# A change to a kernel

A Trainium2 kernel in Tile. Each change is traced through the code before it is run; then its result is given, and at the end why.

## The inputs

From the reference program:

~~~python
D_MODEL = 2048
BATCH = 1
SEQ = 512
DEPTH = 1
CHUNK = 64
D_MIX = D_MODEL
D_HGRN = D_MIX // 2
HGRN_HEAD_DIM = 128
HGRN_HEADS = D_HGRN // HGRN_HEAD_DIM
D_SSM = D_MIX - D_HGRN
SSM_HEAD_DIM = 64
SSM_HEADS = D_SSM // SSM_HEAD_DIM
SSM_GROUPS = 4
SSM_HPG = SSM_HEADS // SSM_GROUPS
SSM_STATE = 128
SSM_CONV = 4
SSM_CONV_DIM = D_SSM + 2 * SSM_GROUPS * SSM_STATE
D_IN_PROJ = 4 * D_HGRN + D_SSM + SSM_CONV_DIM + SSM_HEADS
D_FF = 5632
FFN_CONV = 3
N_MOD = 6
EPS = 1e-6
DT_MIN = 1e-3
DT_MAX = 1e-1
A_MIN = 1.0
A_MAX = 16.0
kernel_name = 'hybrid_hgrn2_ssd_convffn_adaln'
_first_inputs = setup_inputs
_narrow_inputs = setup_inputs
~~~

The reference program's inputs, by name, type and shape:

~~~text
x: float32 [1, 512, 2048]
c: float32 [1, 2048]
w_mod: float32 [1, 2048, 12288]
b_mod: float32 [1, 12288]
norm1_w: float32 [1, 2048]
w_in: float32 [1, 2048, 7184]
hgrn_lb: float32 [2, 1024]
hgrn_gnorm_w: float32 [1, 1024]
ssd_conv_w: float32 [1, 4, 2048]
ssd_conv_b: float32 [1, 2048]
ssd_dt_bias: float32 [1, 16]
ssd_a_log: float32 [1, 16]
ssd_d: float32 [1, 16]
ssd_norm_w: float32 [1, 1024]
w_out: float32 [1, 2048, 2048]
norm2_w: float32 [1, 2048]
ffn_w_up: float32 [1, 2048, 11264]
ffn_conv_w: float32 [1, 3, 11264]
ffn_conv_b: float32 [1, 11264]
ffn_w_down: float32 [1, 5632, 2048]
final_norm_w: float32 [2048]
~~~

## The kernel

This version passes the check below. Parts that the changes do not touch are left out, as marked.

~~~python
from contextlib import ExitStack
import concourse.bass as bass
from concourse import mybir
from concourse._compat import with_exitstack
from concourse.masks import make_identity
F32 = mybir.dt.float32
F32R = mybir.dt.float32r
I8 = mybir.dt.int8
AF = mybir.ActivationFunctionType
ALU = mybir.AluOpType
PSUM = bass.MemoryType.PSUM
P = 128
S = 512
NT = S // P
D = 2048
KT = D // P
DH = 1024
HEADS = 8
GROUPS = 4
HPG = 4
HD = 64
DFF = 5632
NF = DFF // P
EPS = 1e-6
C_Q, C_F, C_V, C_G, C_Z, C_X, C_B, C_C, C_DT = 0, 1024, 2048, 3072, 4096, 5120, 6144, 6656, 7168
SEGMENTS = ((0, 0, 2), (1, 0, 2), (2, 0, 4), (1, 2, 6), (0, 2, 8), (2, 4, 10), (1, 6, 12), (None, 0, 16),
            (2, 10, 16), (0, 8, 16), (1, 12, 16))
LEVELS = (1, 2, 4, 8, 16, 32, 64)
@with_exitstack
def hybrid_block_kernel(
    ctx: ExitStack,
    tc,
    x, c, w_mod, b_mod, norm1_w, w_in, hgrn_lb, hgrn_gnorm_w, ssd_conv_w, ssd_conv_b,
    ssd_dt_bias, ssd_a_log, ssd_d, ssd_norm_w, w_out, norm2_w, ffn_w_up, ffn_conv_w,
    ffn_conv_b, ffn_w_down, final_norm_w, out,
):
    nc = tc.nc
    xd = x.rearrange("b s d -> (b s) d")
    outd = out.rearrange("b s d -> (b s) d")
    wmod, win, wout, wup, wdn = w_mod[0], w_in[0], w_out[0], ffn_w_up[0], ffn_w_down[0]
    cst = ctx.enter_context(tc.tile_pool(name="cst", bufs=1))
    big = ctx.enter_context(tc.tile_pool(name="big", bufs=15))
    wst = ctx.enter_context(tc.tile_pool(name="wst", bufs=5))
    modp = ctx.enter_context(tc.tile_pool(name="modp", bufs=2))
    tmp = ctx.enter_context(tc.tile_pool(name="tmp", bufs=9))
    sml = ctx.enter_context(tc.tile_pool(name="sml", bufs=3))
    psa = ctx.enter_context(tc.tile_pool(name="psa", bufs=6, space=PSUM))
    psm = ctx.enter_context(tc.tile_pool(name="psm", bufs=2, space=PSUM))
    uid = [0]
    def nm(s):
        uid[0] += 1
        return f"{s}_{uid[0]}"
    def E(dtype=F32, name="e", tag="e"):
        return big.tile([P, 2048], dtype, tag=tag, name=nm(name), bufs={"e": 13, "y": 2, "a": 2}[tag])
    def T(name="t", dtype=F32):
        return tmp.tile([P, 512], dtype, tag="t", name=nm(name))
    def ACC(name="acc"):
        return psa.tile([P, 512], F32, tag="acc", name=nm(name))
    def MIS(name="mis"):
        return psm.tile([P, 512], F32, tag="mis", name=nm(name))
    def SM(cols, name="s"):
        return sml.tile([P, cols], F32, tag=f"s{cols}", name=nm(name))
    def CT(shape, name, dtype=F32):
        return cst.tile(shape, dtype, tag=name, name=name)
    V, A, G, PE = nc.vector, nc.scalar, nc.gpsimd, nc.tensor
    def bc(ap, shape):
        return ap.unsqueeze(len(ap.shape)).broadcast_to(shape)
    ident = CT([P, P], "ident")
    make_identity(nc, ident)
    ones = CT([P, P], "ones")
    V.memset(ones, 1.0)
    tri = CT([P, P], "tri")
    G.affine_select(out=tri, in_=ones, pattern=[[1, P]], base=0, channel_multiplier=-1,
                    compare_op=ALU.is_ge, fill=0.0)
    tri64 = CT([P, P], "tri64")
    V.tensor_copy(out=tri64, in_=tri)
    V.memset(tri64[0:64, 64:128], 0.0)
    suf = CT([P, P], "suf")
# ... lines 79 to 82 left out
    V.tensor_copy(out=l1m[0:64, 0:64], in_=suf[0:64, 0:64])
    V.tensor_scalar(out=l1m[64:128, 64:128], in0=tri[64:128, 64:128], scalar1=-1.0, scalar2=None, op0=ALU.mult)
    expo = CT([P, 32], "expo")
    V.memset(expo, -0.5)
    def vec_rows(parts, name, q=nc.gpsimd):
        rows = T(name + "r")
        r = 0
        for ap, k in parts:
            q.dma_start(out=rows[r:r + k, 0:P], in_=ap)
            r += k
        return rows, r, name
    def vec_t(rows, n, name):
        ps = MIS()
        PE.transpose(out=ps[:, 0:n], in_=rows[0:n, 0:P], identity=ident[0:n, 0:n])
        t = CT([P, n], name)
        V.tensor_copy(out=t, in_=ps[:, 0:n])
        return t
    def r1(ap):
        return ap.rearrange("o (r p) -> (o r) p", p=P)
    def r2(ap):
        return ap.rearrange("o w (r p) -> (o w r) p", p=P)
    rows_c = vec_rows([(r1(c), KT)], "cT", nc.sync)
    cT = vec_t(*rows_c)
    csig = SM(KT)
    A.activation(out=csig, in_=cT, func=AF.Sigmoid)
    V.tensor_tensor(out=cT, in0=cT, in1=csig, op=ALU.mult)
    def wchunk(dram, k0, nk, pieces):
        raw = wst.tile([P, 2, 512], F32, tag="raw", name=nm("raw"))
        hi = wst.tile([P, 2, 512], F32R, tag="hi", name=nm("whi"), bufs=2)
        lo = wst.tile([P, 2, 512], F32R, tag="lo", name=nm("wlo"), bufs=2)
        o = w = 0
        parts = []
        for c0, n in pieces:
            nc.sync.dma_start(
                out=raw[:, 0:nk, o:o + n],
                in_=dram[k0 * P:(k0 + nk) * P, c0:c0 + n].rearrange("(k p) n -> p k n", p=P))
            if n < P:
                shp = [P, nk, HD // n, n]
                parts.append((hi[:, 0:nk, o:o + HD].rearrange("p k (r n) -> p k r n", n=n),
                              hi[:, 0:nk, o + HD:o + P].rearrange("p k (r n) -> p k r n", n=n),
                              raw[:, 0:nk, o:o + n].unsqueeze(2).broadcast_to(shp)))
            else:
                w = o + n
            o += n
        if w:
            parts.insert(0, (hi[:, 0:nk, 0:w], lo[:, 0:nk, 0:w], raw[:, 0:nk, 0:w]))
        with tc.high_priority(offset=600):
            for h_, l_, r_ in parts:
                A.copy(out=h_, in_=r_)
                V.tensor_tensor(out=l_, in0=r_, in1=h_.bitcast(F32), op=ALU.subtract)
        return hi, lo
    def mm3(ps, lh, ll, rh, rl, first, last):
        PE.matmul(out=ps, lhsT=lh, rhs=rh, start=first, stop=False)
        PE.matmul(out=ps, lhsT=lh, rhs=rl, start=False, stop=False)
        PE.matmul(out=ps, lhsT=ll, rhs=rh, start=False, stop=last)
    modT = CT([P, 64], "modT")
    MCOL = {0: 0, 1: 16, 3: 32, 4: 48}
    def mod_unit(part, j4):
        acc = modp.tile([P, 512], F32, tag="macc", name=nm("macc"))
        c0 = part * D + j4 * 512
        for q in range(8):
            m = wst.tile([P, 2, 512], F32, tag="raw", name=nm("m"))
            nc.sync.dma_start(out=m, in_=wmod[q * 256:(q + 1) * 256, c0:c0 + 512].rearrange("(k p) n -> p k n", p=P))
            for k in range(2):
                kt = 2 * q + k
                if kt == 0:
                    V.tensor_scalar(out=acc, in0=m[:, k, :], scalar1=cT[:, kt:kt + 1], scalar2=None, op0=ALU.mult)
                else:
                    V.scalar_tensor_tensor(out=acc, in0=m[:, k, :], scalar=cT[:, kt:kt + 1], in1=acc,
                                           op0=ALU.mult, op1=ALU.add)
            if q < 7:
                yield
        ps = MIS()
        if part in (2, 5):
            PE.matmul(out=ps, lhsT=ones, rhs=acc, start=True, stop=True)
            g = gates[part][:, j4 * 512:(j4 + 1) * 512]
            V.tensor_tensor(out=g, in0=g, in1=ps, op=ALU.add)
        else:
            for i in range(4):
                PE.matmul(out=ps[:, i:i + 1], lhsT=acc[:, i * P:(i + 1) * P], rhs=ones[:, 0:1], start=True, stop=True)
            k = 4 * j4
            o = MCOL[part] + k
            V.tensor_tensor(out=modT[:, o:o + 4], in0=ps[:, 0:4], in1=bT[:, part * 16 + k:part * 16 + k + 4],
                            op=ALU.add)
            if part == 4:
                V.scalar_tensor_tensor(out=modT[:, o:o + 4], in0=modT[:, o:o + 4], scalar=1.0, in1=n2T[:, k:k + 4],
                                       op0=ALU.add, op1=ALU.mult)
        yield
    bg = []
    rate, credit = [0], [0]
    def tick(n=None):
        credit[0] += rate[0] if n is None else n
        while credit[0] >= 1:
            credit[0] -= 1
            while bg:
                if next(bg[0], "end") == "end":
                    bg.pop(0)
                else:
                    break
    def mod_pair(j2):
        acc = modp.tile([P, 512], F32, tag="macc", name=nm("macc"))
        for q in range(8):
            m = wst.tile([P, 2, 512], F32, tag="raw", name=nm("m"))
# ... lines 186 to 208 left out
    gates = {}
    def gate_tile(part):
        g = E(name="gate", tag="a")
        nc.scalar.dma_start(out=g, in_=b_mod[0, part * D:(part + 1) * D].partition_broadcast(P))
        gates[part] = g
    def rstd_of(ssq, n, width):
        ms = SM(n, "ms")
        V.tensor_scalar(out=ms, in0=ssq, scalar1=1.0 / width, scalar2=EPS, op0=ALU.mult, op1=ALU.add)
        r = SM(n, "rstd")
        G.tensor_tensor(out=r, in0=ms, in1=expo[:, 0:n], op=ALU.pow)
        return r
    def rstd_bcast(rs):
        ps = MIS()
        for t in range(NT):
            PE.matmul(out=ps[:, t * P:(t + 1) * P], lhsT=rs[:, t:t + 1].broadcast_to([P, P]), rhs=ident,
                      start=True, stop=True)
        return ps
    def transposed_one(src, dst, k0, t, evac, ps, n=4):
        for j in range(n):
            PE.transpose(out=ps[:, j * P:(j + 1) * P], in_=src[:, (k0 + j) * P:(k0 + j + 1) * P], identity=ident)
        o = dst.rearrange("p (j s) -> p j s", j=4)[:, k0 % 4:k0 % 4 + n, t * P:(t + 1) * P]
        i = ps[:, 0:n * P].rearrange("p (j s) -> p j s", j=n)
        if evac % 2:
            A.copy(out=o, in_=i)
        else:
            V.tensor_copy(out=o, in_=i)
    def modulate(src, kt, rb, a, sh, hi, lo):
        t = T("hm")
        V.scalar_tensor_tensor(out=t, in0=src, scalar=a, in1=rb, op0=ALU.mult, op1=ALU.mult)
        A.activation(out=hi, in_=t, func=AF.Identity, bias=sh)
        V.scalar_tensor_tensor(out=lo, in0=t, scalar=sh, in1=hi.bitcast(F32), op0=ALU.add, op1=ALU.subtract)
    xs_ = [E(name="x") for _ in range(NT)]
    xT = [E(name="xT", tag="a" if q == 3 else "e") for q in range(4)]
    def x_load(t):
        nc.sync.dma_start(out=xs_[t], in_=xd[t * P:(t + 1) * P, :])
    xr = {}
    def x_rstd(t):
        ssq = SM(1, "ssq")
        A.activation(out=xbc[t].rearrange("p b s -> p (b s)"), in_=xs_[t], func=AF.Square, accum_out=ssq)
        ms = SM(1, "ms")
        xr[t] = r = SM(1, "rstd")
        A.activation(out=ms, in_=ssq, func=AF.Copy, scale=1.0 / D, bias=EPS)
        G.tensor_tensor(out=r, in0=ms, in1=expo[:, 0:1], op=ALU.pow)
    def x_norm(t):
        A.activation(out=xs_[t], in_=xs_[t], func=AF.Copy, scale=xr[t])
        for q in range(4):
            transposed_one(xs_[t], xT[q], 4 * q, t, q < 3, ACC())
# ... lines 256 to 258 left out
    def h_slot(kt):
        q, j = divmod(kt, 4)
        if j == 0:
            htiles[q] = (E(F32R, "hhi"), E(F32R, "hlo"))
        hi, lo = htiles[q]
        hhi[kt], hlo[kt] = hi[:, j * 512:(j + 1) * 512], lo[:, j * 512:(j + 1) * 512]
    def make_h1(kt):
        h_slot(kt)
        src = xT[kt // 4][:, (kt % 4) * 512:(kt % 4 + 1) * 512]
        t = T("hm")
        A.activation(out=t, in_=src, func=AF.Identity, scale=modT[:, 16 + kt:17 + kt], bias=modT[:, kt:kt + 1])
        A.copy(out=hhi[kt], in_=t)
        V.tensor_tensor(out=hlo[kt], in0=t, in1=hhi[kt].bitcast(F32), op=ALU.subtract)
    def make_h2(kt, src, rb):
        h_slot(kt)
        modulate(src, kt, rb, modT[:, 48 + kt:49 + kt], modT[:, 32 + kt:33 + kt], hhi[kt], hlo[kt])
    ytile = []
    def yv(t):
        return ytile[t // 2].rearrange("p (t f) -> p t f", t=2)[:, t % 2, :]
    xbc = {}
    def ssd_block(ps, g, which):
        ch = {0: 2 * g, 1: 2 * g + 1, 2: 8 + g, 3: 12 + g}[which]
        y = T("cy")
        A.activation(out=y, in_=ps, func=AF.Identity, scale=cwT[:, 48 + ch:49 + ch], bias=cbT[:, ch:ch + 1])
        for k in (1, 2, 3):
            V.scalar_tensor_tensor(out=y[:, k:], in0=ps[:, :S - k], scalar=cwT[:, (3 - k) * 16 + ch:(3 - k) * 16 + ch + 1],
                                   in1=y[:, k:], op0=ALU.mult, op1=ALU.add)
        A.activation(out=xbc[g][:, which, :], in_=y, func=AF.Silu)
    drm = ctx.enter_context(tc.tile_pool(name="drm", bufs=1, space=bass.MemoryType.DRAM))
    acrow = drm.tile([64, P], F32, tag="acrow", name="acrow")
# ... lines 289 to 291 left out
    e3 = CT([P, 3, 64], "e3")
    def ssd_dt(src):
        pt = MIS()
        for t in range(NT):
            PE.transpose(out=pt[:, t * P:(t + 1) * P], in_=src[:, t * P:(t + 1) * P], identity=ident)
        xb, e, z, z2, p = (T(s_)[:, 0:64] for s_ in ("xb", "en", "zz", "z2", "pp"))
        def c4(t_):
            return t_.rearrange("p (c h) -> p c h", c=4)
        V.tensor_tensor(out=c4(xb), in0=c4(pt)[:, :, 0:16], in1=dtb.unsqueeze(1).broadcast_to([P, 4, 16]), op=ALU.add)
        V.tensor_tensor(out=c4(xb), in0=c4(pt)[:, :, 64:80], in1=c4(xb), op=ALU.add)
        V.scalar_tensor_tensor(out=e, in0=xb, scalar=-1.0, in1=xb, op0=ALU.mult, op1=ALU.min)
        A.activation(out=e, in_=e, func=AF.Exp)
        V.tensor_scalar(out=z, in0=e, scalar1=2.0, scalar2=None, op0=ALU.add)
        V.reciprocal(out=z, in_=z)
        V.tensor_tensor(out=z, in0=z, in1=e, op=ALU.mult)
        V.tensor_tensor(out=z2, in0=z, in1=z, op=ALU.mult)
        V.tensor_scalar(out=p, in0=z2, scalar1=1.0 / 19, scalar2=None, op0=ALU.mult)
        for k in (17, 15, 13, 11, 9, 7, 5, 3):
            V.scalar_tensor_tensor(out=p, in0=p, scalar=1.0 / k, in1=z2, op0=ALU.add, op1=ALU.mult)
        V.scalar_tensor_tensor(out=p, in0=p, scalar=1.0, in1=z, op0=ALU.add, op1=ALU.mult)
        V.tensor_scalar(out=xb, in0=xb, scalar1=0.0, scalar2=None, op0=ALU.max)
        V.scalar_tensor_tensor(out=dtt, in0=p, scalar=2.0, in1=xb, op0=ALU.mult, op1=ALU.add)
        V.tensor_tensor(out=c4(dta), in0=c4(dtt), in1=an.unsqueeze(1).broadcast_to([P, 4, 16]), op=ALU.mult)
        pc = MIS()
        for i, m in enumerate((tri, suf, ones, tri64, l1m)):
            PE.matmul(out=pc[:, i * 64:(i + 1) * 64], lhsT=m, rhs=dta, start=True, stop=True)
        A.activation(out=e3.rearrange("p a b -> p (a b)"), in_=pc[:, 0:192], func=AF.Exp)
        V.tensor_scalar(out=negb[:, :, :, 0].rearrange("p h c -> p c h"),
                        in0=pc[:, 192:256].rearrange("p (c h) -> p c h", h=16),
                        scalar1=-1.0, scalar2=None, op0=ALU.mult)
        V.tensor_copy(out=negb[:, :, :, 1].rearrange("p h c -> p c h"),
                      in_=pc[:, 256:320].rearrange("p (c h) -> p c h", h=16))
        pr = MIS()
        PE.matmul(out=pr[0:64, 0:P], lhsT=dta, rhs=tri64, start=True, stop=True)
        ar = T("acr")
        V.tensor_copy(out=ar[0:64, 0:P], in_=pr[0:64, 0:P])
        nc.gpsimd.dma_start(out=acrow, in_=ar[0:64, 0:P])
    def ssd_mix(g):
# ... lines 330 to 333 left out
        dt3 = dtt.rearrange("p (c h) -> p c h", h=16)
        hs = slice(4 * g, 4 * g + 4)
        if not ytile:
            ytile.extend([E(name="y", tag="y"), E(name="y", tag="y")])
        ea = E(name="xdt", tag="a")
        xdt = ea[:, 0:1024].rearrange("p (c f) -> p c f", c=4)
        xdec = ea[:, 1024:2048].rearrange("p (c f) -> p c f", c=4)
        def ycols(cp):
            return ytile[cp].rearrange("p (t f) -> p t f", t=2)[:, :, g * 256:(g + 1) * 256]
        def h4(ap):
            return ap.rearrange("p c (h f) -> p c h f", h=4)
        ps = MIS()
        for t in range(NT):
            PE.matmul(out=ps[:, t * P:(t + 1) * P], lhsT=xb[:, 2, t * P:(t + 1) * P],
                      rhs=xb[:, 3, t * P:(t + 1) * P], start=True, stop=True)
            yield 0
        cbm = T("cbm")
        V.tensor_tensor(out=cbm.rearrange("p (c t) -> p c t", c=4), in0=ps.rearrange("p (c t) -> p c t", c=4),
                        in1=tri.unsqueeze(1).broadcast_to([P, 4, P]), op=ALU.mult)
        mt = {}
        def decay(h):
            hh = 4 * g + h
            m = mt[h] = T("mm")
            nc.gpsimd.dma_start(out=m.rearrange("p (c t) -> p c t", c=4),
                                in_=acrow.rearrange("(c h) t -> h c t", h=16)[hh].partition_broadcast(P))
            m8 = m.rearrange("p (a t) -> p a t", a=8)
            V.tensor_tensor(out=m8, in0=m8, in1=bc(negb[:, hh, :, :].rearrange("p c b -> p (c b)"), [P, 8, 64]),
                            op=ALU.add)
            V.tensor_scalar(out=m, in0=m, scalar1=0.0, scalar2=None, op0=ALU.min)
            A.activation(out=m, in_=m, func=AF.Exp)
            V.tensor_tensor(out=m, in0=m, in1=cbm, op=ALU.mult)
        decay(0)
        for cp in range(2):
            ps = MIS()
            for cc in range(2):
                for b in range(2):
                    t = 2 * cp + cc
                    PE.transpose(out=ps[:, cc * 256 + b * P:cc * 256 + (b + 1) * P], in_=xb[:, b, t * P:(t + 1) * P],
                                 identity=ident)
                    yield 0
            xv = ps.rearrange("p (c h f) -> p c h f", c=2, h=4)
            shp = [P, 2, 4, HD]
            c2 = slice(2 * cp, 2 * cp + 2)
            V.tensor_tensor(out=h4(xdt[:, c2, :]), in0=xv, in1=bc(dt3[:, c2, hs], shp), op=ALU.mult)
            V.tensor_tensor(out=h4(ycols(cp)), in0=xv,
                            in1=bc(dskip[:, hs].unsqueeze(1).broadcast_to([P, 2, 4]), shp), op=ALU.mult)
            V.tensor_tensor(out=h4(xdec[:, c2, :]), in0=h4(xdt[:, c2, :]), in1=bc(dec[:, c2, hs], shp), op=ALU.mult)
        bt = xb[:, 2, :].rearrange("p (c n) -> p c n", c=4)
        ps = MIS()
        for t in range(NT):
            PE.transpose(out=ps[:, t * P:(t + 1) * P], in_=xb[:, 2, t * P:(t + 1) * P], identity=ident)
            yield 0
        A.copy(out=bt, in_=ps.rearrange("p (c f) -> p c f", c=4))
        yield 3
        hst = []
        pst = None
        for cch in range(3):
            if cch % 2 == 0:
                pst = MIS()
            pc = pst[:, (cch % 2) * 256:(cch % 2 + 1) * 256]
            PE.matmul(out=pc, lhsT=bt[:, cch, :], rhs=xdec[:, cch, :], start=True, stop=True)
            yield 0
            hn = xb[:, cch // 2, (cch % 2) * 256:(cch % 2 + 1) * 256]
            if cch == 0:
                V.tensor_copy(out=hn, in_=pc)
            else:
                V.tensor_tensor(out=hn.rearrange("p (h f) -> p h f", h=4), in0=hst[-1].rearrange("p (h f) -> p h f", h=4),
                                in1=bc(cdb[:, cch, hs], [P, 4, HD]), op=ALU.mult)
                V.tensor_tensor(out=hn, in0=hn, in1=pc, op=ALU.add)
            hst.append(hn)
        for h in range(4):
            if h < 3:
                decay(h + 1)
            ps = MIS()
            for cch in range(4):
                PE.matmul(out=ps[:, cch * HD:(cch + 1) * HD], lhsT=mt[h][:, cch * P:(cch + 1) * P],
                          rhs=xdt[:, cch, h * HD:(h + 1) * HD], start=True, stop=True)
                yield 0
            for cp in range(2):
                yh = ycols(cp)[:, :, h * HD:(h + 1) * HD]
                V.tensor_tensor(out=yh, in0=yh, in1=ps[:, cp * 128:(cp + 1) * 128].rearrange("p (t f) -> p t f", t=2),
                                op=ALU.add)
            if h < 3:
                ps = MIS()
                cch = h + 1
                PE.matmul(out=ps[:, 0:256], lhsT=xb[:, 3, cch * P:(cch + 1) * P], rhs=hst[h], start=True, stop=True)
                t = T("yo")[:, 0:256]
                V.tensor_tensor(out=t.rearrange("p (h f) -> p h f", h=4),
                                in0=ps[:, 0:256].rearrange("p (h f) -> p h f", h=4),
                                in1=bc(eac[:, cch, hs], [P, 4, HD]), op=ALU.mult)
                yo = yv(cch)[:, g * 256:(g + 1) * 256]
                V.tensor_tensor(out=yo, in0=yo, in1=t, op=ALU.add)
                yield 0
    otile = []
    vtiles = {}
    orstd = CT([P, 8, 4], "orstd")
    def ov(t):
        return otile[t // 2].rearrange("p (t f) -> p t f", t=2)[:, t % 2, :]
    def hgrn_f(ps, h, f, k):
        A.activation(out=f, in_=ps, func=AF.Sigmoid)
        V.tensor_scalar(out=f, in0=f, scalar1=omlT[:, h:h + 1], scalar2=lbT[:, h:h + 1], op0=ALU.mult, op1=ALU.add)
        A.activation(out=k, in_=ps, func=AF.Sigmoid, scale=-1.0)
        V.tensor_scalar(out=k, in0=k, scalar1=omlT[:, h:h + 1], scalar2=None, op0=ALU.mult)
    def hgrn_q(ps):
        q = T("q")
        A.activation(out=q, in_=ps, func=AF.Sigmoid)
        V.tensor_tensor(out=q, in0=q, in1=ps, op=ALU.mult)
        return q
    def hgrn_mix(h, f, k, q):
        vt = vtiles[h // 4].rearrange("p (c n) -> p c n", c=4)[:, :, (h % 4) * P:(h % 4 + 1) * P]
        ps = MIS()
        for cch in range(4):
            sl = slice(cch * P, (cch + 1) * P)
            PE.matmul(out=ps[:, sl], lhsT=k[:, sl], rhs=q[:, sl], start=True, stop=True)
            yield 0
        att = T("att")
        V.tensor_tensor(out=att.rearrange("p (c t) -> p c t", c=4), in0=ps.rearrange("p (c t) -> p c t", c=4),
                        in1=ident.unsqueeze(1).broadcast_to([P, 4, P]), op=ALU.mult)
        V.tensor_tensor(out=q, in0=q, in1=f, op=ALU.mult)
        yield 2
        tcur = f
        for lv in LEVELS:
            nb = S // (2 * lv)
            ps = MIS()
            npc = P // (2 * lv)
            qv = q.rearrange("p (b two j) -> p b two j", two=2, j=lv)
            kv = k.rearrange("p (b two j) -> p b two j", two=2, j=lv)
            for cch in range(4):
                PE.matmul(out=ps[:, cch * 64:(cch + 1) * 64], lhsT=k[:, cch * P:(cch + 1) * P],
                          rhs=qv[:, cch * npc:(cch + 1) * npc, 1, :], start=True, stop=True)
                if cch < 3:
                    yield 0
            tv = tcur.rearrange("p (b two) -> p b two", two=2)
            V.tensor_tensor(out=qv[:, :, 1, :], in0=qv[:, :, 1, :], in1=bc(tv[:, :, 0], [P, nb, lv]), op=ALU.mult)
# ... lines 468 to 472 left out
            tcur = tv[:, :, 0]
            yield 2
        kt_ = T("Kt")[:, 0:3 * P]
        ps = MIS()
        for cch in range(3):
            PE.transpose(out=ps[:, cch * P:(cch + 1) * P], in_=k[:, cch * P:(cch + 1) * P], identity=ident)
            yield 0
        A.copy(out=kt_, in_=ps[:, 0:3 * P])
        yield 1
        ps = MIS()
        for cch in range(3):
            sl = slice(cch * P, (cch + 1) * P)
            PE.matmul(out=ps[:, sl], lhsT=kt_[:, sl], rhs=vt[:, cch, :], start=True, stop=True)
            yield 0
        st = T("st")
        V.tensor_copy(out=st[:, 0:P], in_=ps[:, 0:P])
        for cch in (1, 2):
            V.scalar_tensor_tensor(out=st[:, cch * P:(cch + 1) * P], in0=st[:, (cch - 1) * P:cch * P],
                                   scalar=tcur[:, cch:cch + 1], in1=ps[:, cch * P:(cch + 1) * P],
                                   op0=ALU.mult, op1=ALU.add)
        po = MIS()
        for cch in range(4):
            sl = slice(cch * P, (cch + 1) * P)
            PE.matmul(out=po[:, sl], lhsT=att[:, sl], rhs=vt[:, cch, :], start=True, stop=(cch == 0))
            yield 0
            if cch > 0:
                PE.matmul(out=po[:, sl], lhsT=q[:, sl], rhs=st[:, (cch - 1) * P:cch * P], start=False, stop=True)
                yield 0
        if not otile:
            otile.extend([E(name="o"), E(name="o")])
        for cp in range(2):
            A.copy(out=otile[cp].rearrange("p (t f) -> p t f", t=2)[:, :, h * P:(h + 1) * P],
                   in_=po[:, cp * 256:(cp + 1) * 256].rearrange("p (t f) -> p t f", t=2))
        sq = SM(4, "osq")
        for cch in range(4):
            junk = SM(P, "junk")
            A.activation(out=junk, in_=ov(cch)[:, h * P:(h + 1) * P], func=AF.Square, accum_out=sq[:, cch:cch + 1])
        r = rstd_of(sq, 4, P)
        V.tensor_copy(out=orstd[:, h, :], in_=r)
    active, waiting = [], []
    def small(n=1):
        for g_ in active:
            g_[1] -= 1
        for _ in range(n):
            while len(active) < 2 and waiting:
                active.append([waiting.pop(0), 0])
            for g_ in active:
                if g_[1] <= 0:
                    active.remove(g_)
                    w = next(g_[0], None)
                    if w is not None:
                        g_[1] = w
                        active.append(g_)
                    break
    def drain():
        while active or waiting:
            small()
    def feat_group(pieces, blocks, chunk_src=win, kts=range(0, KT, 2), accs=None, span=(0, KT)):
        accs = accs or [ACC() for _ in blocks]
        for k0 in kts:
            hi, lo = wchunk(chunk_src, k0, 2, pieces)
            tick()
            for kk in range(2):
                kt = k0 + kk
                for a_, b_ in zip(accs, blocks):
                    lh, ll = hi[:, kk, b_], lo[:, kk, b_]
                    if pieces[0][1] < P:
                        PE.matmul(out=a_, lhsT=lh, rhs=hhi[kt], start=kt == span[0], stop=False)
                        PE.matmul(out=a_, lhsT=lh, rhs=hlo[kt], start=False, stop=kt == span[1] - 1)
                    else:
                        mm3(a_, lh, ll, hhi[kt], hlo[kt], kt == span[0], kt == span[1] - 1)
                    small()
        return accs
    def tok_group(dram, c0, lhi, llo, order, w=512, before=None):
        accs = [ACC()[:, 0:w] for _ in range(NT)]
        n = len(order)
        for i in range(0, n, 2):
            if before:
                before(order[i])
            hi, lo = wchunk(dram, order[i], 2, [(c0, w)])
            tick()
            for kk in range(2):
                kt = order[i] + kk
                for t in range(NT):
                    ts = slice(t * P, (t + 1) * P)
                    mm3(accs[t], lhi[kt][:, ts], llo[kt][:, ts], hi[:, kk, 0:w], lo[:, kk, 0:w],
                        i + kk == 0, i + kk == n - 1)
                    small()
        return accs
    def bl(i):
        return slice(i * P, (i + 1) * P)
    lmask = {}
    def level_masks():
        one8 = tmp.tile([P, 256], I8, tag="t", name="one8")
        V.memset(one8, 1)
        for h in LEVELS:
            nb = P // (2 * h)
            m = CT([P, 256], f"lm{h}", I8)
            G.affine_select(out=m, in_=one8, pattern=[[0, 4], [-2 * h, nb], [0, h]], base=0,
                            channel_multiplier=1, compare_op=ALU.is_ge, fill=0.0)
            G.affine_select(out=m, in_=m, pattern=[[0, 4], [2 * h, nb], [0, h]], base=h - 1,
                            channel_multiplier=-1, compare_op=ALU.is_ge, fill=0.0)
            lmask[h] = m
    sets = {
        0: [([(C_X, 256), (C_B, P), (C_C, P)], [(0, 0), (0, 1), (0, 2), (0, 3)]),
            ([(C_X + 256, 256)], [(1, 0), (1, 1)])],
        1: [([(C_X + 512, 256), (C_B + 2 * P, P), (C_C + 2 * P, P)], [(2, 0), (2, 1), (2, 2), (2, 3)]),
            ([(C_B + P, P), (C_C + P, P)], [(1, 2), (1, 3)])],
        2: [([(C_X + 768, 256), (C_B + 3 * P, P), (C_C + 3 * P, P)], [(3, 0), (3, 1), (3, 2), (3, 3)]),
            ([(C_DT, 16)], [None])],
    }
    for g in range(4):
# ... lines 585 to 588 left out
    def advance(p, q=8):
        while steps and steps[0] <= (p, q):
            next(gens[steps.pop(0)[0]], None)
    for t in range(NT):
        x_load(t)
    rows_1 = vec_rows([(r1(b_mod), 96), (r1(norm1_w), 16), (r1(norm2_w), 16)], "p1", nc.sync)
    for t in range(NT):
        x_rstd(t)
        x_norm(t)
# ... lines 598 to 606 left out
    def v_group(grp):
        accs = tok_group(win, C_V + 512 * grp, hhi, hlo, list(range(KT)), before=lambda kt: advance(*divmod(9 + 2 * kt + 45, 9)) if not grp else None)
        vt = E(name="v")
        vtiles[grp] = vt
        for t in range(NT):
            A.copy(out=vt[:, t * 512:(t + 1) * 512], in_=accs[t])
    for st, k0, k1 in SEGMENTS:
        if k0 == 2 and st == 1:
            p2 = vec_t(*rows_2)
            gnT, snT, cwT, cbT = p2[:, 0:8], p2[:, 8:16], p2[:, 16:80], p2[:, 80:96]
            lb0, lb1 = p2[:, 96:104], p2[:, 104:112]
            lmx = SM(8)
            V.tensor_tensor(out=lmx, in0=lb0, in1=lb1, op=ALU.max)
            lbT, omlT = CT([P, 8], "lbT"), CT([P, 8], "omlT")
            le0, le1 = SM(8), SM(8)
            V.tensor_tensor(out=le0, in0=lb0, in1=lmx, op=ALU.subtract)
            V.tensor_tensor(out=le1, in0=lb1, in1=lmx, op=ALU.subtract)
            A.activation(out=le0, in_=le0, func=AF.Exp)
            A.activation(out=le1, in_=le1, func=AF.Exp)
            V.tensor_tensor(out=le1, in0=le1, in1=le0, op=ALU.add)
            V.reciprocal(out=le1, in_=le1)
            V.tensor_tensor(out=lbT, in0=le0, in1=le1, op=ALU.mult)
            V.tensor_scalar(out=omlT, in0=lbT, scalar1=-1.0, scalar2=1.0, op0=ALU.mult, op1=ALU.add)
            rows_h = T("ph")[:, 0:48]
            for i, ap in enumerate((ssd_dt_bias, ssd_a_log, ssd_d)):
                nc.gpsimd.dma_start(out=rows_h[:, 16 * i:16 * i + 16], in_=ap[0].partition_broadcast(P))
            dtb, an, dskip = (CT([P, 16], s_) for s_ in ("dtb", "an", "dskip"))
            V.tensor_copy(out=dtb, in_=rows_h[:, 0:16])
            V.tensor_copy(out=dskip, in_=rows_h[:, 32:48])
            A.activation(out=an, in_=rows_h[:, 16:32], func=AF.Exp)
            V.tensor_scalar(out=an, in0=an, scalar1=-1.0, scalar2=None, op0=ALU.mult)
        if st is None:
            v_group(0)
            continue
        accs = [[ACC() for _ in b] for _, b in sets[st]]
        for ka in range(k0, k1, 2):
            advance(ka // 2)
            for (pieces, blocks), ac in zip(sets[st], accs):
                feat_group(pieces, [bl(i) for i in range(len(blocks))], kts=[ka], accs=ac, span=(k0, k1))
            n_piece += 1
            tgt = n_piece * 7 // 2
            advance(*divmod(9 + tgt, 9))
        for (_, blocks), ac in zip(sets[st], accs):
            for b_, a_ in zip(blocks, ac):
                src, d_ = (a_, dtraw) if b_ is None else (a_, xbc[b_[0]][:, b_[1], :])
                if st not in seen:
                    A.copy(out=d_, in_=src)
                else:
                    V.tensor_tensor(out=d_, in0=d_, in1=src, op=ALU.add)
                if k1 == KT and b_ is not None:
                    ssd_block(d_, *b_)
        if k1 == KT and st == 2:
            ssd_dt(dtraw)
        seen.add(st)
    for g in (0, 3, 2, 1):
        waiting.append(ssd_mix(g))
    v_group(1)
    bg.extend(mod_unit(4, j) for j in range(4))
    for pr in range(4):
        h0 = 2 * pr
        rate[0] = 0.5
        accs = feat_group([(C_F + P * h0, 256), (C_Q + P * h0, 256)], [bl(i) for i in range(4)])
        fkt = E(name="FK", tag="a").rearrange("p (a s) -> p a s", a=4)
        for i in range(2):
            f_, k_ = fkt[:, 2 * i, :], fkt[:, 2 * i + 1, :]
            hgrn_f(accs[i], h0 + i, f_, k_)
            waiting.append(hgrn_mix(h0 + i, f_, k_, hgrn_q(accs[2 + i])))
    gate_tile(2)
    bg.extend([mod_unit(2, j) for j in range(4)] + [mod_unit(3, j) for j in range(4)])
    rate[0] = 1.5
    for j in range(2):
        accs = tok_group(win, C_Z + 512 * j, hhi, hlo, list(range(KT)))
        ysq = SM(8, "ysq")
        for t in range(NT):
            sg = T("zs")
            A.activation(out=sg, in_=accs[t], func=AF.Silu)
            yo = yv(t)[:, j * 512:(j + 1) * 512]
            V.tensor_tensor(out=yo, in0=yo, in1=sg, op=ALU.mult)
            for i in range(2):
                A.activation(out=sg[:, 0:256], in_=yo[:, i * 256:(i + 1) * 256], func=AF.Square,
                             accum_out=ysq[:, 2 * t + i:2 * t + i + 1])
        r = rstd_of(ysq, 8, 256)
        for t in range(NT):
            yo = yv(t)[:, j * 512:(j + 1) * 512]
            for i in range(2):
                V.tensor_scalar(out=yo[:, i * 256:(i + 1) * 256], in0=yo[:, i * 256:(i + 1) * 256],
                                scalar1=r[:, 2 * t + i:2 * t + i + 1], scalar2=None, op0=ALU.mult)
    mhi, mlo = [None] * KT, [None] * KT
    mt_ = {}
    def make_mix(kt):
        q, j = divmod(kt, 4)
        if q not in mt_:
            mt_[q] = (E(F32R, "mhi"), E(F32R, "mlo"))
        hi, lo = mt_[q][0][:, j * 512:(j + 1) * 512], mt_[q][1][:, j * 512:(j + 1) * 512]
        mhi[kt], mlo[kt] = hi, lo
        src, col, w = (ov, kt, gnT[:, kt:kt + 1]) if kt < 8 else (yv, kt - 8, snT[:, kt - 8:kt - 7])
        ps = MIS()
        for t in range(NT):
            PE.transpose(out=ps[:, t * P:(t + 1) * P], in_=src(t)[:, col * P:(col + 1) * P], identity=ident)
        A.activation(out=hi, in_=ps, func=AF.Copy, scale=w)
        V.scalar_tensor_tensor(out=lo, in0=ps, scalar=w, in1=hi.bitcast(F32), op0=ALU.mult, op1=ALU.subtract)
    for j in range(2):
        accs = tok_group(win, C_G + 512 * j, hhi, hlo, list(range(KT)))
        if j:
            drain()
        for kt in range(8 + 4 * j, 12 + 4 * j):
            make_mix(kt)
        for t in range(NT):
            sg = T("gs")
            A.activation(out=sg, in_=accs[t], func=AF.Silu)
            for i in range(4):
                h = 4 * j + i
                o = ov(t)[:, h * P:(h + 1) * P]
                V.scalar_tensor_tensor(out=o, in0=o, scalar=orstd[:, h, t:t + 1], in1=sg[:, i * P:(i + 1) * P],
                                       op0=ALU.mult, op1=ALU.mult)
    order = list(range(8, 16)) + list(range(0, 8))
    for kt in range(8):
        make_mix(kt)
    x1 = []
    for t in range(NT):
        x1t = E(name="x1")
        nc.sync.dma_start(out=x1t, in_=xd[t * P:(t + 1) * P, :])
        x1.append(x1t)
    x1T = []
    ssq2 = CT([P, 4, 5], "ssq2")
    for q in range(4):
        x1T.append(E(name="x1T", tag=("y", "y", "a", "e")[q]))
    for n, (c0, w) in enumerate(((0, 512), (512, 512), (1024, 512), (1536, 256), (1792, 256))):
        accs = tok_group(wout, c0, mhi, mlo, order, w)
        cs = slice(c0, c0 + w)
        with tc.high_priority(offset=2000 if n == 4 else 0):
            for t in range(NT):
                m = T("g1")[:, 0:w]
                V.tensor_tensor(out=m, in0=accs[t], in1=gates[2][:, cs], op=ALU.mult)
                V.tensor_tensor(out=x1[t][:, cs], in0=x1[t][:, cs], in1=m, op=ALU.add)
                A.activation(out=m, in_=x1[t][:, cs], func=AF.Square, accum_out=ssq2[:, t, n:n + 1])
                transposed_one(x1[t], x1T[c0 // 512], c0 // P, t, t if n < 4 else 1, MIS(), w // P)
    tick(99)
    with tc.high_priority(offset=2000):
        ssqs = SM(4, "ssq")
        V.tensor_reduce(out=ssqs, in_=ssq2, op=ALU.add, axis=mybir.AxisListType.X)
        rb = rstd_bcast(rstd_of(ssqs, 4, D))
    for kt in range(KT):
        make_h2(kt, x1T[kt // 4][:, (kt % 4) * 512:(kt % 4 + 1) * 512], rb)
    fcw = CT([P, 3 * 2 * NF], "fcw")
    fcb = CT([P, 2 * NF], "fcb")
    fw = r2(ffn_conv_w)
    for i in range(3):
        rows = T("fr")
        nc.scalar.dma_start(out=rows[0:2 * NF, 0:P], in_=fw[i * 2 * NF:(i + 1) * 2 * NF, :])
        ps = MIS()
        PE.transpose(out=ps[:, 0:2 * NF], in_=rows[0:2 * NF, 0:P], identity=ident[0:2 * NF, 0:2 * NF])
        V.tensor_copy(out=fcw[:, i * 2 * NF:(i + 1) * 2 * NF], in_=ps[:, 0:2 * NF])
    rows = T("fr")
    nc.scalar.dma_start(out=rows[0:2 * NF, 0:P], in_=r1(ffn_conv_b))
    ps = MIS()
    PE.transpose(out=ps[:, 0:2 * NF], in_=rows[0:2 * NF, 0:P], identity=ident[0:2 * NF, 0:2 * NF])
    V.tensor_copy(out=fcb, in_=ps[:, 0:2 * NF])
    gate_tile(5)
    bg.extend(mod_unit(5, j) for j in range(4))
    rate[0] = 1
    ahi, alo = [None] * NF, [None] * NF
    def conv3(ps, ch):
        y = T("fy")
        A.activation(out=y, in_=ps, func=AF.Identity, scale=fcw[:, 4 * NF + ch:4 * NF + ch + 1], bias=fcb[:, ch:ch + 1])
        V.scalar_tensor_tensor(out=y[:, 1:], in0=ps[:, :S - 1], scalar=fcw[:, 2 * NF + ch:2 * NF + ch + 1], in1=y[:, 1:],
                               op0=ALU.mult, op1=ALU.add)
        V.scalar_tensor_tensor(out=y[:, 2:], in0=ps[:, :S - 2], scalar=fcw[:, ch:ch + 1], in1=y[:, 2:],
                               op0=ALU.mult, op1=ALU.add)
        return y
    def up(u):
        f0 = 2 * u
        accs = feat_group([(f0 * P, 256), (DFF + f0 * P, 256)], [bl(0), bl(2), bl(1), bl(3)], chunk_src=wup)
        unit = E(F32R, "act", tag=("y", "y", "a")[u % 3])
        for i in range(2):
            f = f0 + i
            yg = conv3(accs[2 * i], f)
            yv_ = conv3(accs[2 * i + 1], NF + f)
            A.activation(out=yg, in_=yg, func=AF.Silu)
            V.tensor_tensor(out=yg, in0=yg, in1=yv_, op=ALU.mult)
            ahi[f], alo[f] = unit[:, i * 512:(i + 1) * 512], unit[:, 1024 + i * 512:1024 + (i + 1) * 512]
            A.copy(out=ahi[f], in_=yg)
            V.tensor_tensor(out=alo[f], in0=yg, in1=ahi[f].bitcast(F32), op=ALU.subtract)
    def down(p):
        for q in range(4):
            accs = tok_group(wdn, q * 512, ahi, alo, list(range(4 * p, 4 * p + 4)))
            cs = slice(q * 512, (q + 1) * 512)
            for t in range(NT):
                m = T("g2")
                V.tensor_tensor(out=m, in0=accs[t], in1=gates[5][:, cs], op=ALU.mult)
                V.tensor_tensor(out=x1[t][:, cs], in0=x1[t][:, cs], in1=m, op=ALU.add)
    def down_last(p):
        whi, wlo = [], []
        for q in range(4):
            whi.append(E(F32R, "dhi").rearrange("p (k n) -> p k n", k=4))
            wlo.append(E(F32R, "dlo").rearrange("p (k n) -> p k n", k=4))
            for h in range(2):
                raw = wst.tile([P, 2, 512], F32, tag="raw", name=nm("raw"))
                k0 = 4 * p + 2 * h
                nc.sync.dma_start(out=raw, in_=wdn[k0 * P:(k0 + 2) * P, q * 512:(q + 1) * 512].rearrange(
                    "(k p) n -> p k n", p=P))
                hs = slice(2 * h, 2 * h + 2)
                A.copy(out=whi[q][:, hs, :], in_=raw)
                V.tensor_tensor(out=wlo[q][:, hs, :], in0=raw, in1=whi[q][:, hs, :].bitcast(F32), op=ALU.subtract)
        cuts = ((0, 512), (512, 512), (1024, 512), (1536, 256), (1792, 256))
        for t in range(NT):
            ts = slice(t * P, (t + 1) * P)
            sq = SM(5, "fsq")
            for n, (c0, w) in enumerate(cuts):
                acc = ACC()[:, 0:w]
                q, o = divmod(c0, 512)
                for k in range(4):
                    f = 4 * p + k
                    mm3(acc, ahi[f][:, ts], alo[f][:, ts], whi[q][:, k, o:o + w], wlo[q][:, k, o:o + w], k == 0, k == 3)
                cs = slice(c0, c0 + w)
                m = T("g2")[:, 0:w]
                V.tensor_tensor(out=m, in0=acc, in1=gates[5][:, cs], op=ALU.mult)
                V.tensor_tensor(out=x1[t][:, cs], in0=x1[t][:, cs], in1=m, op=ALU.add)
                A.activation(out=m, in_=x1[t][:, cs], func=AF.Square, accum_out=sq[:, n:n + 1])
# ... lines 826 to 841 left out
    NP = NF // 4
# ... lines 843 to 852 left out
_INS = ['x', 'c', 'w_mod', 'b_mod', 'norm1_w', 'w_in', 'hgrn_lb', 'hgrn_gnorm_w', 'ssd_conv_w', 'ssd_conv_b',
        'ssd_dt_bias', 'ssd_a_log', 'ssd_d', 'ssd_norm_w', 'w_out', 'norm2_w', 'ffn_w_up', 'ffn_conv_w',
        'ffn_conv_b', 'ffn_w_down', 'final_norm_w']
_OUTS = [((1, 512, 2048), 'float32')]
def kernel(**inputs):
# ... lines 858 to 863 left out
    for name in _INS:
        a = _np.ascontiguousarray(inputs[name])
        arrays[f"in_{name}_dram"] = a
        args.append(nc.dram_tensor(f"in_{name}_dram", a.shape, mybir.dt.from_np(a.dtype), kind="ExternalInput").ap())
    for i, (shape, dtype) in enumerate(_OUTS):
        import numpy as np
        args.append(nc.dram_tensor(f"out_{i}_dram", shape, mybir.dt.from_np(np.dtype(dtype)), kind="ExternalOutput").ap())
# ... lines 871 to 875 left out
~~~

## The check

Each version is built for the chip and then run in the instruction-level simulator with its race detector on. The run must end, and the outputs must be finite and agree with the reference within bounds. A version can fail by a data race, a semaphore race, a deadlock, NaN or inf, wrong values, a read of memory that it has not written, or a refusal by the build. The simulator fills memory that was never written with NaN and refuses most reads of bytes that still belong to an earlier tile. Tile gives a tile its slot at its first write; tiles of one tag take their slots in the order in which the code first writes them, while other ready work may be reordered; a deadlock over slots is found when the kernel is built. The race detector takes semaphore waits and drains, with what follows from them, as order. Queue order serves between TensorE's matmuls and transposes, except in the row-tile case below; on another engine it does not order a compute instruction's write after an earlier compute instruction's read, whatever the distance. It also counts as data races, when nothing orders them, two engines on one PSUM bank and 32-partition quadrant, reads included; two matmuls from different row tiles of one tiling mode into one bank and quadrant; and two Pool instructions in which different Q7 cores both read or both write the same 16 partitions, the cores being counted from each operand's start partition. A wait on an engine's compute instruction covers its earlier compute instructions. Most reads of SBUF or PSUM bytes last written under another tensor's name are refused, padding included.

## Change 1, to the kernel above

~~~diff
--- before.py
+++ after.py
@@ -44,8 +44,9 @@
     modp = ctx.enter_context(tc.tile_pool(name="modp", bufs=2))
     tmp = ctx.enter_context(tc.tile_pool(name="tmp", bufs=9))
     sml = ctx.enter_context(tc.tile_pool(name="sml", bufs=3))
-    psa = ctx.enter_context(tc.tile_pool(name="psa", bufs=6, space=PSUM))
+    psa = ctx.enter_context(tc.tile_pool(name="psa", bufs=5, space=PSUM))
     psm = ctx.enter_context(tc.tile_pool(name="psm", bufs=2, space=PSUM))
+    psx = ctx.enter_context(tc.tile_pool(name="psx", bufs=1, space=PSUM))
     uid = [0]
     def nm(s):
         uid[0] += 1
@@ -54,9 +55,16 @@
         return big.tile([P, 2048], dtype, tag=tag, name=nm(name), bufs={"e": 13, "y": 2, "a": 2}[tag])
     def T(name="t", dtype=F32):
         return tmp.tile([P, 512], dtype, tag="t", name=nm(name))
-    def ACC(name="acc"):
+    third = [0]
+    def ACC(name="acc", sixth=False):
+        if sixth:
+            return psx.tile([P, 512], F32, tag="six", name=nm(name))
         return psa.tile([P, 512], F32, tag="acc", name=nm(name))
     def MIS(name="mis"):
+        if third[0]:
+            third[0] = third[0] % 3 + 1
+            if third[0] == 1:
+                return psx.tile([P, 512], F32, tag="six", name=nm(name))
         return psm.tile([P, 512], F32, tag="mis", name=nm(name))
     def SM(cols, name="s"):
         return sml.tile([P, cols], F32, tag=f"s{cols}", name=nm(name))
@@ -409,6 +417,7 @@
                 PE.matmul(out=ps[:, cch * HD:(cch + 1) * HD], lhsT=mt[h][:, cch * P:(cch + 1) * P],
                           rhs=xdt[:, cch, h * HD:(h + 1) * HD], start=True, stop=True)
                 yield 0
+            yield 3
             for cp in range(2):
                 yh = ycols(cp)[:, :, h * HD:(h + 1) * HD]
                 V.tensor_tensor(out=yh, in0=yh, in1=ps[:, cp * 128:(cp + 1) * 128].rearrange("p (t f) -> p t f", t=2),
@@ -424,7 +433,7 @@
                 yo = yv(cch)[:, g * 256:(g + 1) * 256]
                 V.tensor_tensor(out=yo, in0=yo, in1=t, op=ALU.add)
                 yield 0
-    otile = []
+    otile, heads = [], []
     vtiles = {}
     orstd = CT([P, 8, 4], "orstd")
     def ov(t):
@@ -509,6 +518,7 @@
             A.activation(out=junk, in_=ov(cch)[:, h * P:(h + 1) * P], func=AF.Square, accum_out=sq[:, cch:cch + 1])
         r = rstd_of(sq, 4, P)
         V.tensor_copy(out=orstd[:, h, :], in_=r)
+        heads.append(h)
     active, waiting = [], []
     def small(n=1):
         for g_ in active:
@@ -532,9 +542,9 @@
         for k0 in kts:
             hi, lo = wchunk(chunk_src, k0, 2, pieces)
             tick()
-            for kk in range(2):
-                kt = k0 + kk
-                for a_, b_ in zip(accs, blocks):
+            for a_, b_ in zip(accs, blocks):
+                for kk in range(2):
+                    kt = k0 + kk
                     lh, ll = hi[:, kk, b_], lo[:, kk, b_]
                     if pieces[0][1] < P:
                         PE.matmul(out=a_, lhsT=lh, rhs=hhi[kt], start=kt == span[0], stop=False)
@@ -551,10 +561,10 @@
                 before(order[i])
             hi, lo = wchunk(dram, order[i], 2, [(c0, w)])
             tick()
-            for kk in range(2):
-                kt = order[i] + kk
-                for t in range(NT):
-                    ts = slice(t * P, (t + 1) * P)
+            for t in range(NT):
+                ts = slice(t * P, (t + 1) * P)
+                for kk in range(2):
+                    kt = order[i] + kk
                     mm3(accs[t], lhi[kt][:, ts], llo[kt][:, ts], hi[:, kk, 0:w], lo[:, kk, 0:w],
                         i + kk == 0, i + kk == n - 1)
                     small()
@@ -638,7 +648,7 @@
         if st is None:
             v_group(0)
             continue
-        accs = [[ACC() for _ in b] for _, b in sets[st]]
+        accs = [[ACC(sixth=(st < 2 and (i, j) == (1, 1))) for j in range(len(b))] for i, (_, b) in enumerate(sets[st])]
         for ka in range(k0, k1, 2):
             advance(ka // 2)
             for (pieces, blocks), ac in zip(sets[st], accs):
@@ -658,6 +668,7 @@
         if k1 == KT and st == 2:
             ssd_dt(dtraw)
         seen.add(st)
+    third[0] = 1
     for g in (0, 3, 2, 1):
         waiting.append(ssd_mix(g))
     v_group(1)
@@ -671,10 +682,33 @@
             f_, k_ = fkt[:, 2 * i, :], fkt[:, 2 * i + 1, :]
             hgrn_f(accs[i], h0 + i, f_, k_)
             waiting.append(hgrn_mix(h0 + i, f_, k_, hgrn_q(accs[2 + i])))
-    gate_tile(2)
-    bg.extend([mod_unit(2, j) for j in range(4)] + [mod_unit(3, j) for j in range(4)])
+    mhi, mlo = [None] * KT, [None] * KT
+    mt_ = {}
+    def make_mix(kt):
+        while len(heads) < 8:
+            yield 1
+        q, j = divmod(kt, 4)
+        if q not in mt_:
+            mt_[q] = (E(F32R, "mhi"), E(F32R, "mlo"))
+        hi, lo = mt_[q][0][:, j * 512:(j + 1) * 512], mt_[q][1][:, j * 512:(j + 1) * 512]
+        mhi[kt], mlo[kt] = hi, lo
+        src, col, w = (ov, kt, gnT[:, kt:kt + 1]) if kt < 8 else (yv, kt - 8, snT[:, kt - 8:kt - 7])
+        ps = MIS()
+        for t in range(NT):
+            PE.transpose(out=ps[:, t * P:(t + 1) * P], in_=src(t)[:, col * P:(col + 1) * P], identity=ident)
+            yield 0
+        A.activation(out=hi, in_=ps, func=AF.Copy, scale=w)
+        V.scalar_tensor_tensor(out=lo, in0=ps, scalar=w, in1=hi.bitcast(F32), op0=ALU.mult, op1=ALU.subtract)
+        made.add(kt)
+    made = set()
+    def need_mix(kt):
+        while not {kt, kt + 1} <= made:
+            small()
+    bg.extend(mod_unit(p_, j) for p_, j in ((3, 0), (3, 1), (2, 0), (2, 1), (2, 2), (2, 3), (3, 2), (3, 3)))
     rate[0] = 1.5
     for j in range(2):
+        if j:
+            gate_tile(2)
         accs = tok_group(win, C_Z + 512 * j, hhi, hlo, list(range(KT)))
         ysq = SM(8, "ysq")
         for t in range(NT):
@@ -691,26 +725,12 @@
             for i in range(2):
                 V.tensor_scalar(out=yo[:, i * 256:(i + 1) * 256], in0=yo[:, i * 256:(i + 1) * 256],
                                 scalar1=r[:, 2 * t + i:2 * t + i + 1], scalar2=None, op0=ALU.mult)
-    mhi, mlo = [None] * KT, [None] * KT
-    mt_ = {}
-    def make_mix(kt):
-        q, j = divmod(kt, 4)
-        if q not in mt_:
-            mt_[q] = (E(F32R, "mhi"), E(F32R, "mlo"))
-        hi, lo = mt_[q][0][:, j * 512:(j + 1) * 512], mt_[q][1][:, j * 512:(j + 1) * 512]
-        mhi[kt], mlo[kt] = hi, lo
-        src, col, w = (ov, kt, gnT[:, kt:kt + 1]) if kt < 8 else (yv, kt - 8, snT[:, kt - 8:kt - 7])
-        ps = MIS()
-        for t in range(NT):
-            PE.transpose(out=ps[:, t * P:(t + 1) * P], in_=src(t)[:, col * P:(col + 1) * P], identity=ident)
-        A.activation(out=hi, in_=ps, func=AF.Copy, scale=w)
-        V.scalar_tensor_tensor(out=lo, in0=ps, scalar=w, in1=hi.bitcast(F32), op0=ALU.mult, op1=ALU.subtract)
+        if j == 0:
+            waiting.extend(make_mix(kt) for kt in range(8, 12))
     for j in range(2):
         accs = tok_group(win, C_G + 512 * j, hhi, hlo, list(range(KT)))
         if j:
             drain()
-        for kt in range(8 + 4 * j, 12 + 4 * j):
-            make_mix(kt)
         for t in range(NT):
             sg = T("gs")
             A.activation(out=sg, in_=accs[t], func=AF.Silu)
@@ -719,9 +739,8 @@
                 o = ov(t)[:, h * P:(h + 1) * P]
                 V.scalar_tensor_tensor(out=o, in0=o, scalar=orstd[:, h, t:t + 1], in1=sg[:, i * P:(i + 1) * P],
                                        op0=ALU.mult, op1=ALU.mult)
+    waiting.extend(make_mix(kt) for kt in list(range(12, 16)) + list(range(0, 8)))
     order = list(range(8, 16)) + list(range(0, 8))
-    for kt in range(8):
-        make_mix(kt)
     x1 = []
     for t in range(NT):
         x1t = E(name="x1")
@@ -732,7 +751,7 @@
     for q in range(4):
         x1T.append(E(name="x1T", tag=("y", "y", "a", "e")[q]))
     for n, (c0, w) in enumerate(((0, 512), (512, 512), (1024, 512), (1536, 256), (1792, 256))):
-        accs = tok_group(wout, c0, mhi, mlo, order, w)
+        accs = tok_group(wout, c0, mhi, mlo, order, w, before=need_mix)
         cs = slice(c0, c0 + w)
         with tc.high_priority(offset=2000 if n == 4 else 0):
             for t in range(NT):
~~~

### Trace

1. The diff, hunk by hunk.
 - Pools: `psa` goes from 6 to 5 banks; the new `psx` has 1 (tag "six"); `psm` stays at 2.
 - `ACC(sixth=True)` takes "six". `MIS` rotates over "mis", "mis", "six" once `third[0]` is nonzero.
 - `ssd_mix`: `yield 3` between the `mt[h]` matmuls and the adds into `ycols`.
 - `heads` is new; `hgrn_mix` appends to it at its end.
 - `feat_group` and `tok_group`: accumulator loop outside, `kk` inside.
 - Sets 0 and 1: accumulator (1,1) comes from "six"; `third[0] = 1` follows the segments.
 - `make_mix` becomes a generator run by `small()`, with `made` and `need_mix`. The order of `bg` changes, and `gate_tile(2)` (tag "a") moves to Z, j=1.
 - `make_mix(8..11)` is queued after Z, j=0. `make_mix(12..15, 0..7)` is queued after both G passes, and so runs after the `x1` loads (tag "e").
 - The `wout` groups get `before=need_mix`.

2. PSUM space: 5+2+1 = 8 banks of 2 KiB, which is all of PSUM. Sets 0 and 1 need 4+2 = 6 accumulators: five "acc" and one "six". Set 2 has 4+1 = 5. During the segments `third[0]` is 0, so no `MIS` meets a "six" accumulator. It fits.

3. Loop swap. For accumulator t, `start` is set at `i + kk == 0` and `stop` at `n - 1`. With kk inside, each accumulator still gets kk=0 before kk=1, and each has its own bank, so no `start` clears another group's bits. In `feat_group`, `kt == span[0]` likewise comes first. Values are unchanged.

4. Rotation: 1→2 (mis), 2→3 (mis), 3→1 (six). Any three consecutive `MIS` tiles can be held at once, so a tile can be held up only while one three or more back is still held. With two slots it was two or more back.

5. Do five accumulators deadlock against FK (tag "a", 2 slots)? In pr=1 the fourth accumulator needs one that `hgrn_f` of pr=0 frees. That write goes to FK0, which needs an `xdt` slot from the second pair of `ssd_mix`. Printed yields per `ssd_mix`: 4+8+4+1+3+(5·4+3) = 43, so 44 calls. A pair takes about 88 + 5 idle = 93 `small()` calls, so the second pair ends near 186. `hgrn_q` of pr=1 is coded at 64+64+64 = 192, and the last "yo" of the pair comes near 172. All "t" tiles needed come earlier, so there is no cycle. (Parts of `ssd_mix` are left out; this count uses the printed yields.)

6. FK2 for pr=3's fourth accumulator needs heads 0 and 1 finished. They start near 186 and take about 96 calls, ending near 282, before 320 where q7 is written. That closes on the printed yields; a few lines of `hgrn_mix` are left out.

7. Z gating needs every `ssd_mix` complete. The first gating is coded at call 384, against about 186. The G, j=0 gating needs heads 0..3, which end near 378 against 512. Heads 4..7 come before `drain()`. Both hold.

8. Could `gates[2]` be missing when `mod_unit(2, 0)` ends? The pr loop gives 32·0.5 = 16 steps and each Z or G group gives 12. Part 4 has 32 steps, (3,0) and (3,1) end at 48, and (2,0) ends at 56, in G, j=1. `gate_tile(2)` was called in Z, j=1. (2,2) and (2,3) end at 72 and 80; the total is 64 after G and 100 after three `wout` groups, the third being the first to read columns 1024 on. (2,2) is done by then. Part 3 finishes by `tick(99)`.

9. Generator mechanics. `while len(heads) < 8: yield 1` cannot starve the heads: the queue is FIFO, so every `hgrn_mix` has started before `make_mix(8)` becomes active. `make_mix(8..11)` reads `yv` columns 0..511, gated in Z, j=0. `drain()` finishes them.

10. Slots of tag "e": 13. Around `wout`, in order of first write:
 - `otile`: 2 tiles, live until the last transpose of `make_mix(0..7)` reads them, since `ov(t)` serves kt < 8.
 - mhi/mlo of q=2: 2 tiles, written by `make_mix(8..11)` no later than `drain()`, read by all five `wout` groups. Total 4.
 - `nc.sync.dma_start(out=x1t, ...)` four times: coded before any further `make_mix` runs. Total 8. These live to the end. The hhi/hlo and v tiles are free by then.
 - q=3 pair from `make_mix(12)`: 10. q=0 pair from `make_mix(0)`: 12.
 - q=1 pair from `make_mix(4)`: mhi is the 13th and mlo the 14th.
 In the passing kernel all `make_mix` calls preceded the `x1` loads, so the 14th was `x1[3]`, and `otile` was already fully read by earlier code.

11. Can mlo of q=1 get a slot? All mhi/mlo pairs feed later `wout` groups, and `x1` stays. Only `otile` can be released. Each `otile` tile holds columns of all eight heads, so release needs the transposes of kt=7: `in_=src(t)[:, col * P:(col + 1) * P]` with col=7, for t=0,1 (first tile) or t=2,3 (second).

12. Can the kt=7 transposes run first? They write a `MIS` tile. The tile of kt=4 is read by `V.scalar_tensor_tensor(out=lo, in0=ps, ...)`, and `lo` lies in mlo of q=1, which has no slot. So ps of kt=4 stays held. The V instructions of kt=5 and kt=6 write the same mlo tile, so their ps tiles stay held too. These are three consecutive `MIS` tiles, filling both "mis" slots and "six". ps of kt=7 needs a fourth.

13. Does reordering help? First writes within a tag keep code order, so the `x1` tiles cannot fall behind mlo. A `mod_unit` tile falling between them only takes its place in the rotation; ps of kt=4, 5 and 6 still need all three slots before ps of kt=7. The cycle is: mlo(q=1) waits for `otile`; `otile` waits for the kt=7 transposes; these wait for a `MIS` slot; every `MIS` slot waits for mlo(q=1).

14. Weighing. Steps 2 to 9 leave no fault. Steps 10 to 13 give a cycle over slots on every schedule, resting on the printed `bufs` of 13, two `MIS` banks and one "six". It should be found while the kernel is built, before any value or race is examined. The forecast is a deadlock over slots in the `make_mix(4..7)` part of the first `wout` group.

Verdict before the run: it deadlocks (chance of passing: 5 in 100).

### Result

The version deadlocked.

~~~text
DeadlockException: Deadlock detected!
Tile mlo_1101_6770 (needed by I-6803, InstTensorScalarPtr from kernel.py::701) is waiting for a slot of tag 'e' of pool 'big' (bufs=13); all of that tag's slots are held by mhi_1036_6423, mhi_1063_6523, mhi_1078_6637, mhi_1100_6769, mlo_1037_6424, mlo_1064_6524, mlo_1079_6638, o_685_4277, o_686_4278, x1_1046_6492, x1_1047_6494, x1_1048_6496, x1_1049_6498.
Tile mis_1109_6824 (needed by I-6825, InstMatmult from kernel.py::698) is waiting for a slot of tag 'six' of pool 'psx' (bufs=1); all of that tag's slots are held by mis_1102_6771.
Tile whi_1128_6937 (needed by I-6940, InstTensorCopy from kernel.py::139) is waiting for a slot of tag 'hi' of pool 'wst' (bufs=2); all of that tag's slots are held by whi_1105_6807, whi_1111_6855.
Tile m_1150_7090 (needed by I-7091, InstDMACopy from kernel.py::153) is waiting for a slot of tag 'raw' of pool 'wst' (bufs=5); all of that tag's slots are held by raw_1127_6936, raw_1131_6970, raw_1136_7008, raw_1141_7045, raw_1147_7084.
If the tiles on a line above must be live at the same time, raise bufs= for their tag or give some of them another tag.
  line 890, in kernel: with _tile.TileContext(nc) as tc:
~~~

## Trying a fix

Steps 10 to 13 found it: `mlo_1101_6770` is the fourteenth "e" tile, `o_685_4277` and `o_686_4278` hold two of 13, and `mis_1102_6771` keeps "six". One slot is missing; writing `x1[3]` (`x1_1049_6498`) after `make_mix(7)` supplies it.

~~~diff
--- before.py
+++ after.py
@@ -745,5 +745,6 @@
     for t in range(NT):
         x1t = E(name="x1")
-        nc.sync.dma_start(out=x1t, in_=xd[t * P:(t + 1) * P, :])
+        if t < NT - 1:
+            nc.sync.dma_start(out=x1t, in_=xd[t * P:(t + 1) * P, :])
         x1.append(x1t)
     x1T = []
@@ -753,4 +754,6 @@
     for n, (c0, w) in enumerate(((0, 512), (512, 512), (1024, 512), (1536, 256), (1792, 256))):
         accs = tok_group(wout, c0, mhi, mlo, order, w, before=need_mix)
+        if n == 0:
+            nc.sync.dma_start(out=x1[NT - 1], in_=xd[(NT - 1) * P:NT * P, :])
         cs = slice(c0, c0 + w)
         with tc.high_priority(offset=2000 if n == 4 else 0):
~~~

While `make_mix(4)` writes, "e" holds 2 `otile`, 3 `x1` and 8 mhi/mlo tiles: exactly 13. `need_mix(6)` puts the kt=7 transposes before the moved load, so `otile` can give up its slots. Then 8 + 4 + `x1T[3]` again makes 13. The load still precedes every read of `x1[3]`. No slot is to spare, and a race or another slot cycle hidden behind this one remains possible, but the counts favour a pass. Chance of passing: 87 in 100.

The patched version passed the check.

The pass confirms that 13 slots of tag `e` suffice once `x1[3]` is written after the mixes, and that nothing behind this deadlock fails the check; the patched version was not run on a chip. The patch cures the fault. The generators, the rotation and `need_mix` all stay. Only the load of `x1[3]` loses its place ahead of the deferred mixes. No other printed place needs mending.

## Why change 1 failed

The deciding rule is the check's statement on Tile: tiles of one tag are first written in the order in which the code writes them. Before the change every `make_mix` call preceded the `x1` loads, so the tile over the limit was `x1[3]`, and the last reads of `otile` were already coded. The change put all four loads ahead of the work that frees `otile`.

On a chip. The build stops while the instructions are being ordered, so no program exists and nothing reaches a chip.

The trace in hindsight. Steps 10 to 12 decided it, and the message's list of holders matches them. That the `ps` tiles of kt=5 and kt=6 hold both `mis` slots is not shown by the message. Step 13 is wrong in one clause: with a `mod_unit` tile between `ps` of kt=5 and kt=6, `ps` of kt=4, 5 and 6 would not need all three slots, because kt=6 would come to "six", which kt=4 holds. The cycle would still stand, because the transposes of kt=6 read `otile` too. Steps 5 and 6 rested on partly left-out `ssd_mix` and `hgrn_mix`; no cycle from them appears in the message, and the patched version passes with those lines.

To carry over. When work that fills tiles of a shared tag is deferred into generators, list the tag's first writes in the new code order and check that, at each one, the tiles still live leave it a slot, or that the work which frees one can run without it. A long-lived tile may be written ahead of that work where the slots suffice, as three of the `x1` tiles are in the patched version. Check the PSUM tiles that this freeing work needs in the same way.
